# A change to a kernel

A Trainium2 kernel in raw Bass. Each change is traced through the code before it is run; then its result is given, and at the end why.

## The inputs

From the reference program:

~~~python
D_MODEL = 1024
BATCH = 1
SEQ = 256
DEPTH = 2
CHUNK = 64
Q_BLOCK = 128
HEAD_DIM = 64
N_HEADS_DIFF = 4
N_HEADS_SB = 4
N_HEADS_FOX = 4
DIFF_VDIM = 2 * HEAD_DIM
WIDTH_DIFF = N_HEADS_DIFF * DIFF_VDIM
WIDTH_SB = N_HEADS_SB * HEAD_DIM
WIDTH_FOX = N_HEADS_FOX * HEAD_DIM
N_BRANCH = 3
ROPE_THETA = 10000.0
N_EXPERTS = 8
TOP_K = 2
D_FF = 3584
ALPHA = (2 * DEPTH) ** 0.25
BETA = (8 * DEPTH) ** -0.25
N_DENSE = (DEPTH + 1) // 2
N_MOE = DEPTH // 2
SPLIT_SIZES = (
    N_HEADS_DIFF * 2 * HEAD_DIM,
    N_HEADS_DIFF * 2 * HEAD_DIM,
    WIDTH_DIFF,
    WIDTH_SB, WIDTH_SB, WIDTH_SB,
    WIDTH_FOX, WIDTH_FOX, WIDTH_FOX,
    N_HEADS_FOX,
    N_BRANCH * D_MODEL,
)
N_IN = sum(SPLIT_SIZES)
kernel_name = "hybrid_diff_stickbreak_fox_moe_deepnorm"
~~~

The reference program's inputs, by name, type and shape:

~~~text
x: float32 [1, 256, 1024]
ln_in_g: float32 [1024]
ln_in_b: float32 [1024]
w_in: float32 [2, 1024, 6148]
b_forget: float32 [2, 4]
lam_q1: float32 [2, 64]
lam_k1: float32 [2, 64]
lam_q2: float32 [2, 64]
lam_k2: float32 [2, 64]
diff_norm_g: float32 [2, 128]
w_up_diff: float32 [2, 512, 1024]
w_up_sb: float32 [2, 256, 1024]
w_up_fox: float32 [2, 256, 1024]
w_out: float32 [2, 1024, 1024]
ln_mix_g: float32 [2, 1024]
ln_mix_b: float32 [2, 1024]
ln_ffn_g: float32 [2, 1024]
ln_ffn_b: float32 [2, 1024]
w_gate_dense: float32 [1, 1024, 3584]
w_up_dense: float32 [1, 1024, 3584]
w_down_dense: float32 [1, 3584, 1024]
w_router: float32 [1, 1024, 8]
b_router: float32 [1, 8]
w_gate_moe: float32 [1, 8, 1024, 3584]
w_up_moe: float32 [1, 8, 1024, 3584]
w_down_moe: float32 [1, 8, 3584, 1024]
~~~

## The kernel

This version passes the check below. Parts that the changes do not touch are left out, as marked.

~~~python
import math
from collections import namedtuple
from contextlib import ExitStack
import numpy as np
import concourse.bass as bass
from concourse import mybir
F32 = mybir.dt.float32
F32R = mybir.dt.float32r
I32 = mybir.dt.int32
ALU = mybir.AluOpType
ACT = mybir.ActivationFunctionType
AX = mybir.AxisListType.X
P = 128
D = 1024
SEQ = 256
DEPTH = 2
TILES = SEQ // P
KT = D // P
CHUNK = 64
HD = 64
N_EXP = 8
D_FF = 3584
FC = D_FF // 512
# ... lines 24 to 28 left out
MIX_UNITS, ITEM_UNITS = 36, 42
MIX_BASE = [0, MIX_UNITS + ITEM_UNITS]
DENSE_BASE = MIX_UNITS
MOE_BASE = 2 * MIX_UNITS + ITEM_UNITS
U_F, U_GATE, U_UP, U_OUT = 12, 14, 26, 32
SLOTS_A, SLOTS = 7, 16
LOOP_SLOTS = 14
HRING, MOE_HRING = 4, 3
# ... lines 37 to 45 stand in the diff
OVER, TWICE = 5, 2 * N_EXP
# ... lines 47 to 53 stand in the diff
BANK = [2, 2, 4, 2, 4, 2]
Q_BLK = {"diff": 0, "sb": 8, "fox": 12}
K_BLK = {"diff": 4, "sb": 10, "fox": 14}
CAT_OFF = {"diff": 0, "sb": 512, "fox": 768}
# ... lines 58 to 99 left out
    half = HD // 2
# ... lines 101 to 107 left out
def mixer_stream(w_in, w_up_diff, w_up_sb, w_up_fox, w_out):
    stream = np.zeros((DEPTH, MIX_UNITS, P, 2048), w_in.dtype)
    def put(k, w, r0, r1, c0, c1):
        part = w[:, r0:r1, c0:c1].reshape(DEPTH, -1, P, c1 - c0).transpose(0, 2, 1, 3)
# ... lines 112 to 124 left out
def item_stream(w_gate, w_up, w_down):
    n = w_gate.shape[0]
    stream = np.empty((n + 1, ITEM_UNITS, P, 2048), w_gate.dtype)
    for f in range(FC):
        k = 6 * f - 2 if f else 0
        for j, w in enumerate((w_gate, w_up)):
            part = w[0, :, 512 * f:512 * f + 512].reshape(2, 4, P, 512).transpose(0, 2, 1, 3)
            stream[0, k + 2 * j:k + 2 * j + 2] = part.reshape(2, P, 2048)
        k = 6 * f + 8 if f < FC - 1 else ITEM_UNITS - 2
        part = w_down[0, 512 * f:512 * f + 512, :].reshape(2, 2, P, D).transpose(0, 2, 1, 3)
        stream[0, k:k + 2] = part.reshape(2, P, 2048)
    def experts(rows, k0, w0, source, layout):
        for g in range(4):
            width, units = layout.width[g], layout.units[g]
            m = source.stop - source.start
            for k, w in ((layout.gate[g], w_gate), (layout.up[g], w_up)):
                part = w[source, :, w0:w0 + width].reshape(m, units, KT // units, P, width)
                stream[rows, k0 + k:k0 + k + units] = part.transpose(0, 1, 3, 2, 4).reshape(m, units, P, 2048)
            k = k0 + layout.down[g]
            part = w_down[source, w0:w0 + width, :].reshape(m, units, 2, P, D)
# ... lines 145 to 160 stand in the diff
    _before = [x for x in range(_g) if slot_of(x) == slot_of(_g)][-1:]
# ... lines 162 to 177 stand in the diff
          ln_mix, ln_ffn, w_router, b_router, w_item, out):
    with ExitStack() as ctx:
        cursor = [18 * 1024]
        def at(name, shape, dt, offset):
            return nc.alloc_sbuf_tensor_at(name, shape, dt, offset=offset)
        def size(shape):
            return (int(np.prod(shape[1:])) * 4 + 31) // 32 * 32
        def place(name, shape, dt=F32):
            offset = cursor[0]
            cursor[0] += size(shape)
            return at(name, shape, dt, offset)
# ... lines 189 to 196 stand in the diff
        act_at = cursor[0]
        act_hi = place("act_hi", [P, KT, SEQ], F32R)
        act_lo = place("act_lo", [P, KT, SEQ], F32R)
        cat = place("cat", [P, TILES, D])
        small = place("small", [P, 64])
        f_hi = place("f_hi", [P, 2, 4 * NF], F32R)
        cst_at = cursor[0]
        cst = place("cst", [P, N_CONST])
        shared_at = (cst_at + COLS["mfox"][0] * 4 + 31) // 32 * 32
        small_mix = place("small_mix", [P, SMALL_MIX])
        p_at = cursor[0]
# ... lines 208 to 214 left out
        v_sb = place("v_sb", [P, TILES, D])
        gates_at = cursor[0]
        gates = place("gates", [P, TILES, 3, D])
        assert cursor[0] <= top, cursor[0]
        q_stage = at("q_stage", [P, 2, TILES, 512], F32, p_at)
        ln_gb = at("ln_gb", [P, 2, D], F32, p_at)
        hd_hi = at("hd_hi", [P, KT, SEQ], F32R, qkT_at)
        hd_lo = at("hd_lo", [P, KT, SEQ], F32R, qkT_at + KT * SEQ * 4)
        cursor[0] = gates_at
        d_sig = place("d_sig", [P, TILES, 512])
        d_hid = place("d_hid", [P, TILES, 512])
# ... lines 226 to 233 stand in the diff
        x_rt = at("x_rt", [P, KT, SEQ], F32, act_at)
        cursor[0] = act_at
        x_hi = place("x_hi", [P, KT, P], F32R)
        x_lo = place("x_lo", [P, KT, P], F32R)
        hidT_at = cursor[0]
        hid_hi = place("hid_hi", [P, KT, P], F32R)
        hid_lo = place("hid_lo", [P, KT, P], F32R)
        hidT = at("hidT", [P, 4, P], F32, hidT_at)
        cursor[0] = shared_at
        rt = place("rt", [P, RT])
        sig = place("sig", [P, 1024])
        hid_at = cursor[0]
        hid = place("hid", [P, 1024])
        d_at = cursor[0]
        d_hi = place("d_hi", [P, D], F32R)
        d_lo = at("d_lo", [P, D], F32R, hid_at)
        prod = at("prod", [P, 5 * OVER * TWICE], F32, d_at)
        scat = place("scat", [P, TILES, P], F32R)
        gath = place("gath", [P, TILES, P])
# ... lines 253 to 266 stand in the diff
            a, b = COLS[name]
            return cst[:, a:b]
        ident = c("ident")
        iota = c("iota")
# ... lines 271 to 317 left out
        ahead = by_tile(N_EXP)
# ... lines 319 to 322 left out
        key = route(N_EXP)
        rank = route(N_EXP)
        at_pos = route(N_EXP * N_EXP).rearrange("p (a b) -> p a b", a=N_EXP)
        vals = route(6 * N_EXP).rearrange("p (r e) -> p r e", r=6)
        rkm = vals[:, 0:2, :]
        cwe = vals[:, 2:4, :]
        cnt = vals[:, 5, :]
# ... lines 330 to 332 left out
        ftab = tab[:, 4, :]
# ... lines 334 to 339 left out
        pair_gt, pair_eq = (prod[:, 128 * k:128 * k + 128].rearrange("p (t a b) -> p t a b", t=TILES, a=N_EXP) for k in range(2))
        assert rused[0] <= RT, rused[0]
        itab = ctx.enter_context(nc.sbuf_tensor("itab", [P, 16], I32))
        w_rt = ctx.enter_context(nc.sbuf_tensor("w_rt", [P, KT, N_EXP], F32))
# ... lines 344 to 350 stand in the diff
        s_cst = sem("const_loaded")
        s_par = sem("params_loaded")
        s_x = [sem(f"x_loaded_{t}") for t in range(TILES)]
# ... lines 354 to 407 left out
        s_tab = sem("items_listed")
# ... lines 409 to 426 left out
        s_dch = sem("vector_chain")
# ... lines 428 to 432 left out
        def hold(eng, semaphore, value):
            eng.wait_ge(semaphore, value)
            eng.sem_inc(s_passed, 1)
        FIRST_BANKS = (4, 5)
# ... lines 437 to 442 stand in the diff
                self.big = BIG[i]
                self.n = i if turn is None else turn + i
# ... lines 445 to 451 stand in the diff
            def unit(self, k):
# ... lines 453 to 461 stand in the diff
                return HI_BEFORE[self.at + k] + 1
            def next_banks(self):
                return (0, 1) if self.big else (1, 3)
            def next_split(self):
                return Item(self.n + 1) if not self.big and self.x_big() else None
            def split_from(self):
                return 3 if self.turn is None and self.n and Item(self.n - 1).next_split() else 0
            def next_col(self):
                return SEQUENCE[self.n + 1][1] if self.turn is None else self.col + 1
            def x_big(self):
                return self.turn is None and BIG[self.n + 1]
# ... lines 473 to 493 left out
        @block.sync
        def _(sp):
            def load(g, src):
# ... lines 497 to 507 stand in the diff
            sp.dma_start(ln_gb[:], ln_in.rearrange("(o m) d -> o m d", o=1).to_broadcast([P, 2, D])).then_inc(s_gbf, 16)
            sp.dma_start(ident, consts[:, 0:P]).then_inc(s_id, 16)
            first_load(0)
            sp.dma_start(h[:, 1, :], x[0, P:2 * P]).then_inc(s_x[1], 16)
            for k in range(1, 4):
                first_load(k)
            sp.dma_start(cst[:, P:N_CONST], consts[:, P:N_CONST]).then_inc(s_cst, 16)
            for l in range(DEPTH):
                for k in range(0 if l else 4, MIX_UNITS):
# ... lines 517 to 544 stand in the diff
                    sp.wait_ge(s_h, norm_done(2 * DEPTH, t, half))
                    sp.dma_start(out[0, t * P:t * P + P, cols], h[:, t, cols]).then_inc(s_out, 16)
            sp.wait_ge(s_out, 16 * 2 * TILES)
        @block.gpsimd
        def _(pool):
            pool.dma_start(lamq, lam_qk.rearrange("(o l) m d -> o l m d", o=1).to_broadcast([P, DEPTH, 4, HD])).then_inc(s_par, 16)
            for l in range(DEPTH):
                pool.dma_start(bfc[:, l:l + 1], b_forget[l:l + 1].rearrange("o f -> f o")).then_inc(s_par, 16)
            pool.dma_start(diffg2, diff_g.rearrange("(o l) f -> o l f", o=1).to_broadcast([P, DEPTH, P])).then_inc(s_par, 16)
            pool.dma_start(b_rt, b_router.to_broadcast([P, N_EXP])).then_inc(s_par, 16)
            pool.dma_start(w_rt[:], w_router[0].rearrange("(k p) e -> p k e", p=P)).then_inc(s_par, 16)
            for l in range(DEPTH):
                pool.wait_ge(s_tpl, l * 16 + 8)
                pool.dma_start(ln_gb[:], ln_mix[l:l + 1].to_broadcast([P, 2, D])).then_inc(s_gb, 16)
                pool.wait_ge(s_gm, l * 6 + 2)
                for t in range(TILES):
                    nc.gpsimd.tensor_tensor(cat[:, t, 0:512], gates[:, t, 0, 0:512], gates[:, t, 1, 0:512], ALU.add).then_inc(s_pch, 1)
                if l == 0:
                    pool.wait_ge(s_lnd, 2)
                    pool.dma_start(ln_gb[:], ln_ffn[l:l + 1].to_broadcast([P, 2, D])).then_inc(s_gb, 16)
            pool.wait_ge(s_used, LOOP_BASE)
            pool.dma_start(ln_gb_last[:], ln_ffn[DEPTH - 1:DEPTH].to_broadcast([P, 2, D])).then_inc(s_gbl, 16)
        @block.scalar
        def _(act):
            link_count = [0]
            def link(ins):
                link_count[0] += 1
                ins.then_inc(s_ach, 1)
# ... lines 573 to 579 stand in the diff
            seeds = [0]
            def root(n):
                seeds[0] += 1
                act.wait_ge(s_rv, seeds[0])
# ... lines 584 to 597 left out
            def mixer(l):
# ... lines 599 to 613 left out
                for cc in range(6):
                    split(nb + 2 * cc + 3, words(2 * cc + 3))
                    split(nb + 2 * cc + 4, words(2 * cc + 4))
                    if cc >= 2:
                        act.wait_ge(s_used, nb + (2 * cc + 2))
# ... lines 619 to 640 left out
                def gates_copy(g):
                    act.wait_ge(s_used, nb + (U_GATE + 2 * g + 2))
# ... lines 643 to 675 left out
                def heads_copy(g):
                    kind, t = GROUPS[g]
                    width = 512 if kind == "diff" else 256
# ... lines 679 to 712 left out
                for cc in range(2):
                    split(nb + U_UP + 3 + cc, words(U_UP + 3 + cc))
                    for t in range(TILES):
                        part = gates[:, t, :, 512 * cc:512 * cc + 512]
                        nc.scalar.activation(part, part, ACT.Sigmoid).then_inc(s_sg, 1)
                ahead = 1 if l == 0 else 0
# ... lines 719 to 737 left out
            def dense():
# ... lines 739 to 741 left out
                def sigmoid(f):
                    act.wait_ge(s_used, DENSE_BASE + (6 * f if f else 2))
# ... lines 744 to 770 left out
            def copy_down_hi(it):
                act.wait_ge(s_used, it.unit(it.size))
# ... lines 773 to 783 left out
                                             ACT.Copy).then_inc(s_xh, 1)
            def item(it, before=None, split_from=0):
                def splits(first, last, of=it):
                    for k in range(first, last + 1):
# ... lines 788 to 794 stand in the diff
                    act.wait_ge(s_used, it.unit(it.of.gate[g] + it.of.units[g]))
                    if g:
                        act.wait_ge(s_hd, it.n * 4 + g)
                    if it.big:
                        n = it.of.width[g]
                        nc.scalar.activation(sig[:, 0:n], sums(0, n), ACT.Sigmoid).then_inc(s_sig, 1)
                    else:
                        n = it.of.width[g] // 2
                        nc.scalar.activation(sig[:, 0:n], ps[:, 0, 0:n], ACT.Sigmoid).then_inc(s_sig, 1)
                def hidden_copy(g):
                    act.wait_ge(s_tr, it.n * 4 + (g + 1))
                    n = it.of.width[g] // P
                    if it.big:
                        nc.scalar.activation(hid_hi[:, 0:n, :].rearrange("p b n -> p (b n)"), sums(6, n * P), ACT.Copy).then_inc(s_th, 1)
# ... lines 809 to 815 stand in the diff
                splits(3, ahead[0])
                sigmoid(0)
                splits(ahead[0] + 1, ahead[1])
                hidden_copy(0)
# ... lines 820 to 822 left out
                splits(ahead[1] + 1, ahead[2])
                sigmoid(1)
                splits(ahead[2] + 1, ahead[3])
# ... lines 826 to 868 left out
        def _(dve):
            link_count = [0]
            def link(ins):
                link_count[0] += 1
                ins.then_inc(s_dch, 1)
                dve.wait_ge(s_dch, link_count[0])
            def split(g, n=2048):
                slot = slot_of(g)
# ... lines 877 to 890 left out
            def normalise(src, t, gb):
                link(nc.vector.bn_aggr(mv[:, t, :], bst[:, t].rearrange("p c m -> p (c m)")))
                nc.vector.tensor_scalar(rv[:, 0:1], mv[:, t, 1:2], 1e-5, None, ALU.add).then_inc(s_rv, 1)
# ... lines 894 to 899 left out
                for cols in halves:
                    nc.vector.scalar_tensor_tensor(h[:, t, cols], h[:, t, cols], rn[:, 0:1], gb[:, 1, cols],
                                                   ALU.mult, ALU.add).then_inc(s_h, 1)
# ... lines 903 to 929 left out
            def transposed_lo(job, hi, lo, steps=range(4), layout=JOB):
                for step in steps:
                    t, half, bank = layout[step]
                    dve.wait_ge(s_tph, job * 4 + (step + 1))
                    part = (slice(None), slice(4 * half, 4 * half + 4), slice(t * P, t * P + P))
                    nc.vector.tensor_tensor(lo[part], ps[:, bank, :].rearrange("p (k n) -> p k n", k=4),
                                            hi[part].bitcast(F32), ALU.subtract).then_inc(s_tpl, 1)
            def mixer(l):
# ... lines 938 to 940 left out
                def rope(cc):
                    dve.wait_ge(s_used, nb + (2 * cc + 2))
                    for t in range(TILES):
                        src = ps[:, 2 * cc + t, :].rearrange("p (m h d) -> p m h d", m=8, h=2)
# ... lines 945 to 953 left out
                        nc.vector.tensor_tensor(q_stage[:, cc, t, :], q_stage[:, cc, t, :],
                                                sb_tmp[:, 512 * (t % 2):512 * (t % 2) + 512], ALU.add).then_inc(s_rope, 1)
# ... lines 956 to 963 left out
                pairs = lamq[:, l].rearrange("p (m two) d -> p m two d", two=2)
                link(nc.vector.tensor_tensor(lprod, pairs[:, :, 0, :], pairs[:, :, 1, :], ALU.mult))
                nc.vector.tensor_reduce(lam_s, lprod, AX, ALU.add).then_inc(s_lam, 1)
                nc.vector.tensor_scalar(diffg, diffg2[:, l, :], 1.0 - LAM_INIT[l], None, ALU.mult)
                dve.wait_ge(s_used, nb + (U_F + 2))
                nc.vector.tensor_scalar(f_x, ps[0:NF, 6, 0:SEQ], bfc[:, l:l + 1], None, ALU.add).then_inc(s_fx, 1)
                dve.wait_ge(s_fln, l + 1)
                link(nc.vector.scalar_tensor_tensor(f_l, f_x, 0.0, f_l, ALU.min, ALU.subtract))
                nc.vector.tensor_tensor_scan(f_row, f_l, f_l, 0.0, ALU.add, ALU.min).then_inc(s_Fr, 1)
# ... lines 973 to 975 left out
                def group_first(g):
# ... lines 977 to 990 left out
                    if kind == "sb":
# ... lines 992 to 1003 left out
                        nc.vector.tensor_tensor(u3, u3, mask3, ALU.add).then_inc(s_ei, 1)
# ... lines 1005 to 1034 left out
                def rms(g, meanwhile=None):
# ... lines 1036 to 1041 left out
                    nc.vector.tensor_scalar(rv[:, 0:4], rv[:, 0:4], 1.0 / P, 1e-6, ALU.mult, ALU.add).then_inc(s_rv, 1)
# ... lines 1043 to 1046 left out
                    nc.vector.tensor_tensor(o3, o3, diffg.unsqueeze(1).to_broadcast([P, 4, P]), ALU.mult).then_inc(s_rms, 1)
# ... lines 1048 to 1066 left out
                def gated(cc, b):
                    dve.wait_ge(s_used, nb + (U_UP + 3 * cc + b + 1))
# ... lines 1069 to 1077 left out
                for t in range(TILES):
                    dve.wait_ge(s_pch, l * 2 + (t + 1))
                    m = cat[:, t, 0:512]
                    nc.vector.tensor_tensor(m, m, gates[:, t, 2, 0:512], ALU.add).then_inc(s_mrg, 1)
# ... lines 1082 to 1088 left out
                for t in range(TILES):
                    m = cat[:, t, 512:1024]
                    nc.vector.tensor_tensor(m, gates[:, t, 0, 512:1024], gates[:, t, 1, 512:1024], ALU.add).then_inc(s_half, 1)
                for t in range(TILES):
                    m = cat[:, t, 512:1024]
                    dve.wait_ge(s_half, l * 2 + (t + 1))
                    nc.vector.tensor_tensor(m, m, gates[:, t, 2, 512:1024], ALU.add).then_inc(s_mrg, 1)
# ... lines 1096 to 1098 left out
                ahead = 1 if l == 0 else 0
# ... lines 1100 to 1115 left out
            def dense():
# ... lines 1117 to 1119 left out
                def gate_silu(f):
                    dve.wait_ge(s_dsig, f + 1)
                    nc.vector.tensor_tensor(d_sig[:], ps[:, 0:2, :], d_sig[:], ALU.mult).then_inc(s_dgs, 1)
                def hidden(f):
                    dve.wait_ge(s_used, DENSE_BASE + (6 * f + 2 if f else 4))
# ... lines 1125 to 1127 left out
                    nc.vector.tensor_tensor(d_hid[:], ps[:, 2:4, :], d_sig[:], ALU.mult).then_inc(s_dhd, 1)
# ... lines 1129 to 1162 left out
            def add_item(n, col):
                dve.wait_ge(s_res, 1)
                for q, bank in enumerate(SCATTER_BANKS):
# ... lines 1166 to 1168 left out
                    nc.vector.scalar_tensor_tensor(part_y, ps[:, bank, :], col(t), part_y,
                                                   ALU.mult, ALU.add).then_inc(s_ac, 1)
# ... lines 1171 to 1183 left out
            def item(it, before=None, split_from=0, lists=None):
                def splits(first, last, of=it):
                    for k in range(first, last + 1):
                        if of is None or not of.big:
                            return
                        slot = slot_of(of.at + k)
                        dve.wait_ge(s_hi, of.split(k) + 1)
                        nc.vector.tensor_tensor(w_lo(slot), raw(slot), w_hi[:, of.hi_slot(k), :].bitcast(F32),
                                                ALU.subtract).then_inc(s_lo, 1)
                def gate_silu(g):
                    dve.wait_ge(s_sig, it.n * 4 + (g + 1))
                    if it.big:
                        n = it.of.width[g]
                        nc.vector.tensor_tensor(sig[:, 0:n], sums(0, n), sig[:, 0:n], ALU.mult).then_inc(s_gs, 1)
                    else:
                        n = it.of.width[g] // 2
                        nc.vector.tensor_tensor(sig[:, 0:n], ps[:, 0, 0:n], sig[:, 0:n], ALU.mult).then_inc(s_gs, 1)
                def hidden(g):
                    dve.wait_ge(s_used, it.unit(it.of.up[g] + it.of.units[g]))
                    dve.wait_ge(s_gs, it.n * 4 + (g + 1))
                    dve.wait_ge(s_tr, it.n * 4 + g)
                    if it.big:
                        n = it.of.width[g]
                        nc.vector.tensor_tensor(hid[:, 0:n], sums(2, n), sig[:, 0:n], ALU.mult).then_inc(s_hd, 1)
                    else:
                        n = it.of.width[g] // 2
                        nc.vector.tensor_tensor(hid[:, 0:n], ps[:, 2, 0:n], sig[:, 0:n], ALU.mult).then_inc(s_hd, 1)
                def hidden_lo(g):
                    if it.big:
                        n = it.of.width[g] // P
                        dve.wait_ge(s_th, it.n * 4 + (g + 1))
# ... lines 1215 to 1241 stand in the diff
                dve.wait_ge(s_sT, it.n + 1)
                gather_matrix(column(item_rk, it.next_col()), it.x_big())
                if not it.big:
                    dve.wait_ge(s_sTe, it.n + 1)
                    nc.vector.memset(ps[64:128, 4, :], 0.0)
                    nc.vector.memset(ps[0:64, 5, :], 0.0).then_inc(s_zr, 1)
# ... lines 1248 to 1259 stand in the diff
                splits_to(11)
                gate_silu(2)
                splits_to(12)
                hidden(2)
# ... lines 1264 to 1298 left out
            e88 = [P, N_EXP, N_EXP]
# ... lines 1300 to 1308 left out
            link(nc.vector.tensor_tensor(pair_eq, pair_eq, lower, ALU.mult))
            link(nc.vector.tensor_tensor(pair_gt, pair_gt, pair_eq, ALU.add))
            link(nc.vector.tensor_reduce(ahead, pair_gt, AX, ALU.add))
            link(nc.vector.tensor_scalar(sel, ahead, 1.5, None, ALU.is_lt))
            dve.sem_inc(s_sel, 1)
            link(nc.vector.tensor_scalar(oh1, ahead, 0.0, None, ALU.is_equal))
            link(nc.vector.tensor_tensor(oh2, sel, oh1, ALU.subtract))
            link(nc.vector.tensor_tensor(ahead, oh2, oh1, ALU.subtract))
            link(nc.vector.tensor_tensor(ahead, ahead, logits, ALU.mult))
            nc.vector.tensor_reduce(dd.rearrange("p t e -> p (t e)"), ahead, AX, ALU.add).then_inc(s_rd, 1)
# ... lines 1319 to 1326 stand in the diff
                dve.wait_ge(s_re, 1)
                link(nc.vector.tensor_scalar(w1, ee, 1.0, None, ALU.add))
                link(nc.vector.reciprocal(w1, w1))
                link(nc.vector.tensor_tensor(w2, w1, ee, ALU.mult))
# ... lines 1331 to 1349 stand in the diff
                nc.vector.tensor_tensor(ov2.rearrange("p (i e) -> p i e", i=2), ov.unsqueeze(1).to_broadcast(e28), caps, ALU.is_gt)
                halves = over_vals.rearrange("p r (i e) -> p r i e", i=2)
                nc.vector.tensor_tensor(halves[:, 0:2], item_rk[:, :, 0:N_EXP].unsqueeze(2).to_broadcast([P, 2, 2, N_EXP]),
                                        caps.unsqueeze(1).to_broadcast([P, 2, 2, N_EXP]), ALU.subtract)
                link(nc.vector.tensor_copy(halves[:, 2:5], tab[:, 2:5, 0:N_EXP].unsqueeze(2).to_broadcast([P, 3, 2, N_EXP])))
                link(nc.vector.tensor_tensor_scan(inc, ov2, ov2, 0.0, ALU.add, ALU.max))
                link(nc.vector.tensor_tensor(exc, inc, ov2, ALU.subtract))
            def overflow_items():
                o4 = [P, OVER, TWICE]
                link(nc.vector.tensor_tensor(osel, exc.unsqueeze(1).to_broadcast(o4), c("overj").unsqueeze(2).to_broadcast(o4), ALU.is_equal))
                link(nc.vector.tensor_tensor(osel, osel, ov2.unsqueeze(1).to_broadcast(o4), ALU.mult))
                o5 = [P, 5, OVER, TWICE]
                each = prod[:, 0:5 * OVER * TWICE].rearrange("p (r a b) -> p r a b", r=5, a=OVER)
                link(nc.vector.tensor_tensor(each, osel.unsqueeze(1).to_broadcast(o5), over_vals.unsqueeze(2).to_broadcast(o5), ALU.mult))
# ... lines 1364 to 1370 stand in the diff
            n_loop = dve.value_load(itab[0:1, 0:1], min_val=1, max_val=1 + OVER)
            with dve.Fori(0, n_loop) as j:
                item(Item(STATIC_ITEMS, j), Item(STATIC_ITEMS - 1, j))
            last = Item(STATIC_ITEMS - 1, n_loop)
# ... lines 1375 to 1380 left out
        def _(pe):
# ... lines 1382 to 1387 left out
            def unit(g, banks, kts, width, hi, lo, first, last):
# ... lines 1389 to 1391 left out
                ins.then_inc(s_used, 1)
# ... lines 1393 to 1399 left out
            def transposes(wait, src, steps=range(4), layout=JOB):
# ... lines 1401 to 1412 left out
            def first_units(norm, turned, g, layout=JOB):
                for t in range(TILES):
                    turn_norm(norm, t, layout)
                    for hk in range(2):
# ... lines 1417 to 1420 left out
                        if t == TILES - 1:
                            ins.then_inc(s_used, 1)
            def mixer(l):
# ... lines 1424 to 1433 left out
                def unit_pair(cc, parts_of):
# ... lines 1435 to 1447 left out
                    ins.then_inc(s_used, 2)
# ... lines 1449 to 1467 left out
                for hk in range(2):
# ... lines 1469 to 1475 left out
                    ins.then_inc(s_used, 1)
# ... lines 1477 to 1519 left out
                def heads(g):
                    kind, t = GROUPS[g]
                    pe.wait_ge(s_wte, l * ROUNDS + (ROUNDS_BEFORE[g] + t + 1))
                    width = P if kind == "diff" else HD
# ... lines 1524 to 1579 left out
                for b in range(3):
                    up_tile(0, b, 0).then_inc(s_used, 1)
                for b in range(3):
# ... lines 1583 to 1588 left out
                    ins.then_inc(s_used, 1)
# ... lines 1590 to 1599 left out
                unit_tile(g, 1, 3, range(0, 4), 512, act_hi, act_lo, True, False).then_inc(s_used, 1)
                pe.wait_ge(s_tpl, l * 16 + 12)
                for t in range(TILES):
                    for cc in range(2):
# ... lines 1604 to 1607 left out
                        ins.then_inc(s_used if t else s_y, 1)
            def dense():
# ... lines 1610 to 1622 left out
                def down_unit(f, u, tiles):
# ... lines 1624 to 1635 left out
                    if tiles[-1] == TILES - 1:
                        ins.then_inc(s_used, 1)
# ... lines 1638 to 1653 left out
                before, last = FC - 2, FC - 1
# ... lines 1655 to 1664 left out
            def gather(n, big, banks):
                pe.wait_ge(s_S, n + 1)
                width = P if big else 64
# ... lines 1668 to 1682 left out
            def item(it, before=None):
                def project(g, first, bank, second_half=None):
                    units, width = it.of.units[g], it.of.width[g]
                    n, cols = KT // units, min(512, width)
                    for u in range(units):
                        if second_half and 2 * u == units:
                            second_half(1)
                        k = first + u
                        slot = slot_of(it.at + k)
                        if it.big:
# ... lines 1693 to 1699 stand in the diff
                                for b in range(width // cols):
                                    o = j * width + cols * b
                                    ins = product(ps[:, bank + b, 0:cols], x_hi[:, kt, :], x_lo[:, kt, :],
                                                  wh[:, o:o + cols], wl[:, o:o + cols], kt == 0, kt == KT - 1)
                            else:
                                for b in range(2):
                                    o = j * width + width // 2 * b
                                    ins = nc.tensor.matmul(ps[64 * b:64 * b + 64, bank, 0:width // 2], x_small[:, kt, :],
                                                           raw(slot)[:, o:o + width // 2], start=kt == 0, stop=kt == KT - 1)
                        ins.then_inc(s_used, 1)
# ... lines 1710 to 1714 left out
                def down(g):
# ... lines 1716 to 1719 left out
                    blocks = 2 * it.of.units[g]
                    for u in range(it.of.units[g]):
                        k = it.of.down[g] + u
                        slot = slot_of(it.at + k)
                        if it.big:
# ... lines 1725 to 1731 stand in the diff
                            for half in range(2):
                                o = 1024 * j + 512 * half
                                if it.big:
                                    ins = product(ps[:, 4 + half, :], hid_hi[:, b, :], hid_lo[:, b, :],
                                                  wh[:, o:o + 512], wl[:, o:o + 512], first, last)
                                else:
                                    a = b // (blocks // 2) * 64
                                    ins = nc.tensor.matmul(ps[64 * half:64 * half + 64, 4 + half, :],
                                                           hidT[:, b % (blocks // 2), a:a + 64], raw(slot)[:, o:o + 512],
                                                           start=first, stop=last)
                        ins.then_inc(s_used, 1)
# ... lines 1743 to 1746 left out
                first = before is None
# ... lines 1748 to 1845 left out
~~~

## The check

Each version is built for the chip and then run in the instruction-level simulator with its race detector on. The run must end, and the outputs must be finite and agree with the reference within bounds. A version can fail by a data race, a semaphore race, a deadlock, NaN or inf, wrong values, a read of memory that it has not written, or a refusal by the build. The simulator fills memory that was never written with NaN and refuses most reads of bytes that still belong to an earlier tile.

## Change 1, to the kernel above

~~~diff
--- before.py
+++ after.py
@@ -37,9 +37,10 @@
 KIND = "BSSBSBSS"
 POS_RANK = [0, 7, 6, 1, 5, 2, 4, 3]
 CAP = {"B": 128, "S": 64}
-SEQUENCE = [("H", 0), ("S", 1), ("H", 0), ("S", 2), ("B", 3), ("S", 4), ("B", 5), ("S", 6), ("S", 7)]
+SEQUENCE = [("F", 0), ("S", 1), ("G", 0), ("S", 2), ("B", 3), ("S", 4), ("B", 5), ("S", 6), ("S", 7)]
 STATIC_ITEMS = len(SEQUENCE) - 1
-ITEM_SIZE = {"H": ITEM_UNITS // 2, "B": ITEM_UNITS, "S": ITEM_UNITS}
+ITEM_SIZE = {"F": 18, "G": 24, "B": ITEM_UNITS, "S": ITEM_UNITS}
+SIZE_OF = [ITEM_SIZE[k] for k, _ in SEQUENCE]
 ITEM_AT = [MOE_BASE + sum(ITEM_SIZE[k] for k, _ in SEQUENCE[:i]) for i in range(len(SEQUENCE))]
 LOOP_BASE = ITEM_AT[STATIC_ITEMS]
 HALVES = 1 + N_EXP
@@ -47,7 +48,9 @@
 POSITIONS = 8 + OVER
 Groups = namedtuple("Groups", "width units gate up down")
 WHOLE = Groups([1024, 1024, 1024, 512], [4, 4, 4, 2], [0, 8, 20, 32], [4, 12, 24, 34], [16, 28, 36, 40])
-HALF = Groups([512, 512, 512, 256], [2, 2, 2, 1], [0, 4, 10, 16], [2, 6, 12, 17], [8, 14, 18, 20])
+FORE = Groups([512, 512, 256, 256], [2, 2, 1, 1], [0, 4, 10, 14], [2, 6, 11, 15], [8, 12, 16, 17])
+REST = Groups([512, 512, 512, 512], [2, 2, 2, 2], [0, 4, 10, 16], [2, 6, 12, 18], [8, 14, 20, 22])
+LAYOUT = {"F": FORE, "G": REST, "B": WHOLE, "S": WHOLE}
 SMALL_MIX = 1920
 RT = 824
 GROUPS = [("diff", 1), ("sb", 1), ("fox", 1), ("diff", 0), ("sb", 0), ("fox", 0)]
@@ -145,16 +148,17 @@
             stream[rows, k:k + units] = part.transpose(0, 1, 3, 2, 4).reshape(m, units, P, 2048)
             w0 += width
     experts(slice(1, n), 0, 0, slice(1, n), WHOLE)
-    for i in range(2):
-        experts(slice(HALVES, HALVES + 1), ITEM_UNITS // 2 * i, D_FF // 2 * i, slice(1, 2), HALF)
-    return stream
+    experts(slice(HALVES, HALVES + 1), 0, 0, slice(1, 2), FORE)
+    experts(slice(HALVES, HALVES + 1), ITEM_SIZE["F"], sum(FORE.width), slice(1, 2), REST)
+    pairs = stream.reshape(n + 1, ITEM_UNITS // 2, 2, P, 2048).transpose(0, 1, 3, 2, 4)
+    return pairs.reshape(n + 1, ITEM_UNITS // 2, P, 4096)
 def slot_of(g):
     if g < MOE_BASE:
         return g % SLOTS_A
     if g >= LOOP_BASE:
         g = LOOP_BASE - SLOTS + (g - LOOP_BASE) % LOOP_SLOTS
     k = (g - MOE_BASE) % SLOTS
-    return (MOE_BASE + k) % SLOTS_A if k < SLOTS_A else k
+    return (MOE_BASE + k) % 8 if k < 8 else k
 SLOT_USES = {}
 PREVIOUS_IN_SLOT = {}
 for _g in range(LOOP_BASE + ITEM_UNITS):
@@ -162,16 +166,20 @@
     PREVIOUS_IN_SLOT[_g] = _before[0] if _before else None
     SLOT_USES[_g] = 1 + (SLOT_USES[_before[0]] if _before else 0)
 USES_PER_ITEM = ITEM_UNITS // LOOP_SLOTS
+PAIR_USES = {}
+for _g in range(MOE_BASE, LOOP_BASE + ITEM_UNITS, 2):
+    PAIR_USES[_g] = PAIR_USES[_g + 1] = 1 + sum(slot_of(x) == slot_of(_g) for x in range(MOE_BASE, _g, 2))
 SPLIT_UNITS = [g for g in range(LOOP_BASE + ITEM_UNITS)
                if g < MOE_BASE or SEQUENCE[max(i for i, a in enumerate(ITEM_AT) if a <= g)][0] != "S"]
 SPLIT_INDEX = {_g: _q for _q, _g in enumerate(SPLIT_UNITS)}
 F_PART = {_b + U_F + _hk: _hk for _b in MIX_BASE for _hk in range(2)}
 FULL_UNITS = [g for g in SPLIT_UNITS if g not in F_PART]
 FULL_MIX = MOE_BASE - len(F_PART)
-HI_SLOT = {_g: _q % HRING if _g < MOE_BASE else (_q - FULL_MIX + FULL_MIX % HRING) % MOE_HRING
+HI_SLOT = {_g: _q % HRING if _g < MOE_BASE else (2, 3, 1)[(_q - FULL_MIX) % MOE_HRING]
            for _q, _g in enumerate(FULL_UNITS)}
 HI_BEFORE = {_g: ([x for x in FULL_UNITS[:_q] if HI_SLOT[x] == HI_SLOT[_g]] or [None])[-1]
              for _q, _g in enumerate(FULL_UNITS)}
+HI_LAST = [max(x for x in FULL_UNITS if x < MOE_BASE and HI_SLOT[x] == s) for s in range(HRING)]
 for _g, _hk in F_PART.items():
     HI_BEFORE[_g] = ([x for x in F_PART if x < _g and F_PART[x] == _hk] or [None])[-1]
 def build(nc, x, consts, ln_in, w_mix, b_forget, lam_qk, diff_g,
@@ -189,8 +197,9 @@
         top = 229344
         ring_b_at = (top - (SLOTS - SLOTS_A - 1) * 8192) // 64 * 64
         ring_a_at = cursor[0]
-        raw_a = place("raw_a", [P, SLOTS_A, 2048])
-        lo_a = at("lo_a", [P, SLOTS_A, 2048], F32R, ring_a_at)
+        cursor[0] += SLOTS_A * 8192
+        raw_a = at("raw_a", [P, SLOTS_A + 1, 2048], F32, ring_a_at)
+        lo_a = at("lo_a", [P, SLOTS_A + 1, 2048], F32R, ring_a_at)
         w_hi_at = cursor[0]
         w_hi = place("w_hi", [P, HRING, 2048], F32R)
         h = place("h", [P, TILES, D])
@@ -226,8 +235,6 @@
         dhid_hi = place("dhid_hi", [P, 2, TILES, 4, P], F32R)
         dhid_lo = place("dhid_lo", [P, 2, TILES, 4, P], F32R)
         assert cursor[0] <= gates_at + TILES * 3 * D * 4
-        raw_w = at("raw_w", [P, 2048], F32, w_hi_at + MOE_HRING * 8192)
-        lo_w = at("lo_w", [P, 2048], F32R, w_hi_at + MOE_HRING * 8192)
         ln_gb_last = at("ln_gb_last", [P, 2, D], F32, w_hi_at)
         raw_b = at("raw_b", [P, SLOTS - SLOTS_A - 1, 2048], F32, ring_b_at)
         lo_b = at("lo_b", [P, SLOTS - SLOTS_A - 1, 2048], F32R, ring_b_at)
@@ -253,14 +260,15 @@
         x_small = at("x_small", [P, KT, 64], F32, cst_at + COLS["tri"][0] * 4)
         assert cursor[0] <= ring_b_at, (cursor[0], ring_b_at)
         assert ln_at + 8192 <= ring_b_at + 8192, (ln_at, ring_b_at)
+        def place_in_b(slot):
+            return 14 - slot + 2 * (slot % 2)
         def raw(slot):
-            if slot == SLOTS_A:
-                return raw_w[:]
-            return raw_a[:, slot, :] if slot < SLOTS_A else raw_b[:, SLOTS - 1 - slot, :]
+            return raw_a[:, slot, :] if slot <= SLOTS_A else raw_b[:, place_in_b(slot), :]
+        def raw_pair(slot):
+            both = raw_a[:, slot:slot + 2, :] if slot <= SLOTS_A else raw_b[:, place_in_b(slot):place_in_b(slot) + 2, :]
+            return both.rearrange("p a n -> p (a n)")
         def w_lo(slot):
-            if slot == SLOTS_A:
-                return lo_w[:]
-            return lo_a[:, slot, :] if slot < SLOTS_A else lo_b[:, SLOTS - 1 - slot, :]
+            return lo_a[:, slot, :] if slot <= SLOTS_A else lo_b[:, place_in_b(slot), :]
         def w_upper(g):
             return f_hi[:, F_PART[g], :] if g in F_PART else w_hi[:, HI_SLOT[g], :]
         def c(name):
@@ -344,7 +352,9 @@
         ps = ctx.enter_context(nc.psum_tensor("ps", [P, 8, 512], F32))
         def sem(name):
             return ctx.enter_context(nc.semaphore(name))
-        s_raw = [sem(f"raw_loaded_{s}") for s in range(SLOTS)]
+        s_raw = [sem(f"raw_loaded_{s}") for s in range(SLOTS_A)]
+        s_pair = [sem(f"pair_loaded_{s}") for s in range(SLOTS // 2)]
+        s_last = sem("last_unit_loaded")
         s_hi = sem("hi_split")
         s_lo = sem("lo_split")
         s_used = sem("unit_used")
@@ -437,6 +447,10 @@
         BIG = [k != "S" for k, _ in SEQUENCE]
         def bigs_before(i):
             return sum(BIG[:i])
+        def arrival(g):
+            if g < MOE_BASE:
+                return s_raw[slot_of(g)], 16 * SLOT_USES[g]
+            return s_pair[slot_of(g) // 2], 16 * PAIR_USES[g]
         class Item:
             def __init__(self, i, turn=None):
                 self.turn = turn
@@ -445,7 +459,7 @@
                 kind, position = SEQUENCE[i]
                 self.col = position if turn is None else turn + position
                 self.size = ITEM_SIZE[kind]
-                self.of = HALF if kind == "H" else WHOLE
+                self.of = LAYOUT[kind]
                 self.bigs = bigs_before(i)
                 self.smalls = i - self.bigs if turn is None else turn + (i - self.bigs)
                 self.at = ITEM_AT[i]
@@ -453,9 +467,13 @@
                 return self.at + k if self.turn is None else self.turn * ITEM_UNITS + (self.at + k)
             def split(self, k):
                 return SPLIT_INDEX[self.at + k]
-            def loads(self, k):
-                n = SLOT_USES[self.at + k]
-                return 16 * n if self.turn is None else self.turn * (16 * USES_PER_ITEM) + 16 * n
+            def arrival(self, k):
+                semaphore, n = arrival(self.at + k)
+                if self.turn is None:
+                    return semaphore, n
+                if k == ITEM_UNITS - 1:
+                    return s_last, self.turn * 16 + 16
+                return semaphore, self.turn * (16 * USES_PER_ITEM) + n
             def hi_slot(self, k):
                 return HI_SLOT[self.at + k]
             def hi_free(self, k):
@@ -497,11 +515,18 @@
                 slot, before = slot_of(g), PREVIOUS_IN_SLOT[g]
                 if before is not None:
                     sp.wait_ge(s_used, before + 1)
-                elif slot >= SLOTS_A:
+                sp.dma_start(raw(slot)[:, 0:src.shape[-1]], src).then_inc(s_raw[slot], 16)
+            def load_pair(g, src):
+                slot, before = slot_of(g), PREVIOUS_IN_SLOT[g + 1]
+                if before is not None:
+                    sp.wait_ge(s_used, before + 1)
+                elif slot <= SLOTS_A:
+                    sp.wait_ge(s_used, HI_LAST[0] + 1)
+                else:
                     sp.wait_ge(s_used, MOE_BASE)
-                    if slot == SLOTS - 1:
+                    if slot == SLOTS - 2:
                         sp.wait_ge(s_lnd, 2 * DEPTH)
-                sp.dma_start(raw(slot)[:, 0:src.shape[-1]], src).then_inc(s_raw[slot], 16)
+                sp.dma_start(raw_pair(slot), src).then_inc(s_pair[slot // 2], 16)
             def first_load(k):
                 load(k, w_mix[0, k, :, 0:mix_words(k)])
             sp.dma_start(h[:, 0, :], x[0, 0:P]).then_inc(s_x[0], 16)
@@ -517,28 +542,34 @@
                     load(MIX_BASE[l] + k, w_mix[l, k, :, 0:mix_words(k)])
                 if l == 0:
                     for k in range(ITEM_UNITS):
-                        load(DENSE_BASE + k, w_item[0, k])
-            def half(i, first):
-                for k in range(ITEM_SIZE["H"]):
-                    load(ITEM_AT[i] + k, w_item[HALVES, first + k])
-            half(0, 0)
+                        load(DENSE_BASE + k, w_item[0, k // 2, :, k % 2 * 2048:k % 2 * 2048 + 2048])
+            def part(i, first):
+                for k in range(0, SIZE_OF[i], 2):
+                    load_pair(ITEM_AT[i] + k, w_item[HALVES, (first + k) // 2])
+            part(0, 0)
             hold(sp, s_tab, 1)
             for i in range(1, STATIC_ITEMS):
                 kind, col = SEQUENCE[i]
-                if kind == "H":
-                    half(i, ITEM_SIZE["H"])
+                if kind == "G":
+                    part(i, ITEM_SIZE["F"])
                     continue
                 e = sp.value_load(itab[0:1, col:col + 1], min_val=0, max_val=N_EXP - 1)
-                for k in range(ITEM_UNITS):
-                    load(ITEM_AT[i] + k, w_item[bass.ds(e + 1, 1), k].rearrange("a p n -> p (a n)"))
+                for k in range(0, ITEM_UNITS, 2):
+                    load_pair(ITEM_AT[i] + k, w_item[bass.ds(e + 1, 1), k // 2].rearrange("a p n -> p (a n)"))
             hold(sp, s_tab, 2)
             n = sp.value_load(itab[0:1, 0:1], min_val=1, max_val=1 + OVER)
             with sp.Fori(0, n) as j:
                 e = sp.value_load(itab[0:1, bass.ds(j + SEQUENCE[STATIC_ITEMS][1], 1)], min_val=0, max_val=N_EXP - 1)
-                for k in range(ITEM_UNITS):
+                for k in range(0, ITEM_UNITS - 2, 2):
                     slot = slot_of(LOOP_BASE + k)
-                    hold(sp, s_used, j * ITEM_UNITS + (LOOP_BASE + k - LOOP_SLOTS + 1))
-                    sp.dma_start(raw(slot), w_item[bass.ds(e + 1, 1), k].rearrange("a p n -> p (a n)")).then_inc(s_raw[slot], 16)
+                    hold(sp, s_used, j * ITEM_UNITS + (LOOP_BASE + k + 1 - LOOP_SLOTS + 1))
+                    sp.dma_start(raw_pair(slot), w_item[bass.ds(e + 1, 1), k // 2].rearrange("a p n -> p (a n)")).then_inc(s_pair[slot // 2], 16)
+                k = ITEM_UNITS - 2
+                slot = slot_of(LOOP_BASE + k)
+                hold(sp, s_used, j * ITEM_UNITS + (LOOP_BASE + k + 1 - LOOP_SLOTS + 1))
+                for half, landed in enumerate((s_pair[slot // 2], s_last)):
+                    src = w_item[bass.ds(e + 1, 1), k // 2, :, 2048 * half:2048 * half + 2048]
+                    sp.dma_start(raw(slot + half), src.rearrange("a p n -> p (a n)")).then_inc(landed, 16)
             for t in range(TILES):
                 for half in range(2):
                     cols = slice(512 * half, 512 * half + 512)
@@ -573,7 +604,7 @@
                 act.wait_ge(s_ach, link_count[0])
             def split(g, n=2048):
                 slot = slot_of(g)
-                act.wait_ge(s_raw[slot], 16 * SLOT_USES[g])
+                act.wait_ge(*arrival(g))
                 if HI_BEFORE[g] is not None:
                     act.wait_ge(s_used, HI_BEFORE[g] + 1)
                 nc.scalar.activation(w_upper(g)[:, 0:n], raw(slot)[:, 0:n], ACT.Copy).then_inc(s_hi, 1)
@@ -788,7 +819,7 @@
                         if of is None or not of.big:
                             return
                         slot = slot_of(of.at + k)
-                        act.wait_ge(s_raw[slot], of.loads(k))
+                        act.wait_ge(*of.arrival(k))
                         act.wait_ge(s_used, of.hi_free(k))
                         nc.scalar.activation(w_hi[:, of.hi_slot(k), :], raw(slot), ACT.Copy).then_inc(s_hi, 1)
                 def sigmoid(g):
@@ -809,7 +840,8 @@
                     else:
                         nc.scalar.activation(hidT[:, 0:n // 2, :].rearrange("p b n -> p (b n)"),
                                              ps[:, 6, 0:n // 2 * P], ACT.Copy).then_inc(s_th, 1)
-                ahead = [6, 14, 15, 22, 26, 34, 36, 41] if it.of is WHOLE else [4, 8, 9, 12, 14, 18, 19, 20]
+                ahead = {"W": [6, 14, 15, 22, 26, 34, 36, 41], "F": [4, 8, 9, 12, 13, 16, 17, 17],
+                         "G": [4, 8, 9, 12, 14, 18, 20, 23]}["F" if it.of is FORE else "G" if it.of is REST else "W"]
                 splits(split_from, 2)
                 if before is not None:
                     copy_down_hi(before)
@@ -1215,27 +1247,29 @@
                         nc.vector.tensor_tensor(hid_lo[:, 0:n, :].rearrange("p b n -> p (b n)"),
                                                 sums(6, n * P),
                                                 hid_hi[:, 0:n, :].rearrange("p b n -> p (b n)").bitcast(F32), ALU.subtract).then_inc(s_tl, 1)
-                ahead = ([5, 6, 8, 10, 11, 14, 15, 16, 18, 19, 22, 26, 30, 34, 36, 38, 41] if it.of is WHOLE else
-                         [3, 4, 5, 6, 7, 8, 9, 10, 10, 11, 12, 14, 16, 18, 19, 20, 20])
+                ahead = {"W": [5, 6, 8, 10, 11, 14, 15, 16, 18, 19, 22, 26, 30, 34, 36, 38, 41],
+                         "F": [3, 4, 5, 6, 7, 8, 9, 10, 10, 11, 12, 13, 14, 16, 17, 17, 17],
+                         "G": [3, 4, 5, 6, 7, 8, 9, 10, 10, 11, 12, 14, 16, 18, 20, 22, 23],
+                         }["F" if it.of is FORE else "G" if it.of is REST else "W"]
                 def splits_to(m):
                     splits(ahead[m - 1] + 1 if m else 3, ahead[m])
                 splits(split_from, 2)
                 if before is not None:
                     copy_down_lo(before)
                 splits_to(0)
-                if lists:
+                if lists and lists[0]:
                     lists[0]()
                 splits_to(1)
                 gate_silu(0)
                 if before is not None:
                     add_item(before.n, column(item_cw, before.col))
                 splits_to(2)
-                if lists:
+                if lists and lists[1]:
                     lists[1]()
                 splits_to(3)
                 hidden(0)
                 splits_to(4)
-                if lists:
+                if lists and lists[2]:
                     lists[2]()
                 splits_to(5)
                 hidden_lo(0)
@@ -1248,12 +1282,12 @@
                 splits_to(6)
                 gate_silu(1)
                 splits_to(7)
-                if lists:
+                if lists and lists[3]:
                     lists[3]()
                 splits_to(8)
                 hidden(1)
                 splits_to(9)
-                if lists:
+                if lists and lists[4]:
                     lists[4]()
                 splits_to(10)
                 hidden_lo(1)
@@ -1319,8 +1353,22 @@
             dve.wait_ge(s_rk, 1)
             link(nc.vector.tensor_tensor(rkm, ps[:, 6, 0:TILES * N_EXP].rearrange("p (t e) -> p t e", t=TILES), sel, ALU.mult))
             gather_matrix(lambda t: rkm[:, t, 0:1], True)
-            nc.vector.tensor_copy(cnt, ps[:, 7, 0:N_EXP])
+            link(nc.vector.tensor_copy(cnt, ps[:, 7, 0:N_EXP]))
+            def positions():
+                link(nc.vector.scalar_tensor_tensor(key, cnt, 8.0, c("tie"), ALU.mult, ALU.add))
+                pair = prod[:, 0:64].rearrange("p (a b) -> p a b", a=N_EXP)
+                link(nc.vector.tensor_tensor(pair, key.unsqueeze(1).to_broadcast(e88), key.unsqueeze(2).to_broadcast(e88), ALU.is_gt))
+                link(nc.vector.tensor_reduce(rank, pair, AX, ALU.add))
+                link(nc.vector.tensor_tensor(at_pos, rank.unsqueeze(1).to_broadcast(e88),
+                                             c("posrank").unsqueeze(2).to_broadcast(e88), ALU.is_equal))
+            def numbers():
+                each = prod[:, 0:N_EXP * N_EXP].rearrange("p (a b) -> p a b", a=N_EXP)
+                link(nc.vector.tensor_tensor(each, at_pos, vals[:, 4, :].unsqueeze(1).to_broadcast(e88), ALU.mult))
+                link(nc.vector.tensor_reduce(ftab[:, 0:N_EXP], each, AX, ALU.add))
+                nc.vector.tensor_copy(itab[:, 1:N_EXP], ftab[:, 1:N_EXP]).then_inc(s_tab, 1)
             split(MOE_BASE + 1)
+            positions()
+            numbers()
             tokens_lo(0, FIRST_BANKS)
             split(MOE_BASE + 2)
             def weights():
@@ -1331,19 +1379,11 @@
                 nc.vector.tensor_tensor(oh1, oh1, wide(w1), ALU.mult)
                 link(nc.vector.tensor_tensor(oh2, oh2, wide(w2), ALU.mult))
                 link(nc.vector.tensor_tensor(cwe, oh1, oh2, ALU.add))
-            def positions():
-                link(nc.vector.scalar_tensor_tensor(key, cnt, 8.0, c("tie"), ALU.mult, ALU.add))
-                pair = prod[:, 0:64].rearrange("p (a b) -> p a b", a=N_EXP)
-                link(nc.vector.tensor_tensor(pair, key.unsqueeze(1).to_broadcast(e88), key.unsqueeze(2).to_broadcast(e88), ALU.is_gt))
-                link(nc.vector.tensor_reduce(rank, pair, AX, ALU.add))
-                link(nc.vector.tensor_tensor(at_pos, rank.unsqueeze(1).to_broadcast(e88),
-                                             c("posrank").unsqueeze(2).to_broadcast(e88), ALU.is_equal))
             def by_position():
                 e688 = [P, 6, N_EXP, N_EXP]
                 each = prod[:, 0:6 * N_EXP * N_EXP].rearrange("p (r a b) -> p r a b", r=6, a=N_EXP)
                 link(nc.vector.tensor_tensor(each, at_pos.unsqueeze(1).to_broadcast(e688), vals.unsqueeze(2).to_broadcast(e688), ALU.mult))
                 link(nc.vector.tensor_reduce(tab[:, :, 0:N_EXP], each, AX, ALU.add))
-                nc.vector.tensor_copy(itab[:, 1:N_EXP], ftab[:, 1:N_EXP]).then_inc(s_tab, 1)
             def overflow():
                 e28 = [P, 2, N_EXP]
                 caps = c("caps").rearrange("p (i e) -> p i e", i=2)
@@ -1364,7 +1404,7 @@
                 link(nc.vector.tensor_reduce(tab[:, 0:5, N_EXP:POSITIONS], each, AX, ALU.add))
                 link(nc.vector.tensor_copy(itab[:, N_EXP:POSITIONS + 1], ftab[:, N_EXP:POSITIONS + 1]))
                 nc.vector.tensor_scalar(itab[:, 0:1], inc[:, TWICE - 1:TWICE], 1.0, None, ALU.add).then_inc(s_tab, 1)
-            item(Item(0), None, 3, (weights, positions, by_position, overflow, overflow_items))
+            item(Item(0), None, 3, (weights, None, by_position, overflow, overflow_items))
             for i in range(1, STATIC_ITEMS):
                 item(Item(i), Item(i - 1), Item(i).split_from())
             hold(dve, s_tab, 2)
@@ -1693,7 +1733,7 @@
                             pe.wait_ge(s_lo, it.split(k) + 1)
                             wh, wl = w_hi[:, it.hi_slot(k), :], w_lo(slot)
                         else:
-                            pe.wait_ge(s_raw[slot], it.loads(k))
+                            pe.wait_ge(*it.arrival(k))
                         for j in range(n):
                             kt = u * n + j
                             if it.big:
@@ -1725,7 +1765,7 @@
                             pe.wait_ge(s_lo, it.split(k) + 1)
                             wh, wl = w_hi[:, it.hi_slot(k), :], w_lo(slot)
                         else:
-                            pe.wait_ge(s_raw[slot], it.loads(k))
+                            pe.wait_ge(*it.arrival(k))
                         for j in range(2):
                             b = 2 * u + j
                             first, last = g + b == 0, g == 3 and b == blocks - 1
~~~

### Trace

1. Hunks in order.
- `SEQUENCE`, `ITEM_SIZE`, `LAYOUT`: the two 21-unit halves become F (18 units) and G (24).
- Packing: `w_item` becomes (n+1, 21, P, 4096).
- `slot_of`: MoE k<8 map modulo 8. New `PAIR_USES`, `HI_LAST`; MoE hi slots are 2, 3, 1.
- SBUF: `raw_a`/`lo_a` get an eighth slot over `w_hi` slot 0; `raw_w` goes; ring B is reordered by `place_in_b`.
- Semaphores: 16 `s_raw` become 7 + 8 `s_pair` + `s_last`, again 16. `arrival` replaces `loads`.
- SP: pair loads; the loop's last pair is two DMAs.
- ACT and DVE: `ahead` tables for F and G.
- DVE: `positions` and a new `numbers` run before item 0; `lists[1]` is None; `cnt` is linked.
- PE: waits through `it.arrival`.

2. Layouts. FORE: widths 512+512+256+256 = 1536; gates 0-1, 4-5, 10, 14; ups 2-3, 6-7, 11, 15; downs 8-9, 12-13, 16, 17. That is 0..17, each once. REST: 4×512 = 2048; gates 0-1, 4-5, 10-11, 16-17; ups 2-3, 6-7, 12-13, 18-19; downs 8-9, 14-15, 20-21, 22-23: 24 units. 1536+2048 = 3584 = D_FF, and the second call starts at `sum(FORE.width)`, row unit 18. Width 256 gives 8·256 = 2048 words in one unit. Issue order of groups matches old HALF and WHOLE.

3. DRAM view. `transpose(0, 1, 3, 2, 4)` puts both units of a pair side by side per partition. Dense reads `k // 2, :, k % 2 * 2048...`, the right half. G reads `(18 + k) // 2`, starting at pair 9. Every ITEM_AT is even: 114, 132, 174, 198, 240, 282, 324, 366, 408. Pairs therefore never straddle items.

4. Slots. 114 % 8 = 2, so k = 0..7 gives 2,3,4,5,6,7,0,1; pairs start even. Ring B: slots 8,9→6,7; 10,11→4,5; 12,13→2,3; 14,15→0,1, ascending in each pair. `raw_pair` is contiguous.

5. Are the first MoE loads safe over mixer units? Units 107..113 hold slots 2,3,4,5,6,0,1.
- Pair 114 waits for 108, pair 116 for 110, pair 120 for 113; each covers its lower neighbour.
- Pair 118 takes slots 6 and 7. Slot 7 has no predecessor, so it waits `HI_LAST[0] + 1`. Four F units are excluded, so unit 113 has q=109 (slot 1) and 112 has slot 0. The wait is s_used ≥ 113, covering unit 111 in slot 6 and unit 112 in `w_hi` slot 0.
- Slot 7 starts at ring_a_at + 57344, exactly `w_hi_at`.
- Slots 8..15 wait for MOE_BASE. Ring place 0, where the assert admits the ln buffer, now belongs to pair 14, and `if slot == SLOTS - 2` carries the s_lnd wait. Layer 1's norm precedes MoE, so this wait makes no cycle.

6. Does an MoE hi split hit slot 0? `(2, 3, 1)[...]` never yields 0. Unit 114 follows 110, 115 follows 111, 116 follows 113; `HI_BEFORE` is computed from `HI_SLOT`, so the waits match.

7. `ln_gb_last` lies on `w_hi` slot 0, now raw slot 7. Could the loop still load there? LOOP_BASE = 408, and loop k runs over 6..15, 0..3, that is slots 0, 1, 8..15, 2..5. Slots 6 and 7 are absent. The last slot-7 unit is 407 (293 % 16 = 5), and Pool waits s_used ≥ 408. The overlap is ordered.

8. Pair counts. In the static part pair 130 has slot 2, second use, value 32. Later pairs wait for g+1-16, so an earlier load on that semaphore was consumed. The Trainium skill's DMA page says two DMAs in flight on one semaphore can satisfy each other's wait; this reuse order prevents it. In the loop every pair slot recurs 3 times per 42 units, and `turn * 48 + n` fits.

9. The last loop pair: k=40 is r=12, slots 4 and 5. The first half increments s_pair[2], keeping three increments per turn; the second increments `s_last`, awaited at `turn * 16 + 16` for k = 41 alone. One hold covers both: turn 0 demands 408+41-14+1 = 436, so unit 435 is used. For k=0, turn 0, the hold is 396, past the needed unit 393. For k=12 it is 408, which covers unit 405. Next turn adds 42. No load waits on a unit at or after its own, so no cycle.

10. Split lookahead with three hi slots: split k needs unit k-3 used.
- ACT F: 4,8,9,12,13,16,17,17 needs 1,5,6,9,10,13,14,14: ends of gate0, gate1, first up1, down0, gate2, down1, gate3, gate3. HALF's points were the same through gate3, and its last was later.
- ACT G: 14,18,20,23 needs 11 (gate2), 15 (down1), 17 (gate3), 20 (first down2). WHOLE's 41 needs 38, also within down2.
- DVE F: 13,14,16,17 needs 10, 11, 13, 14: gate2, up2, down1, gate3, matching HALF. G: 20,22,23 needs 17, 19, 20: gate3, up3, down2, like WHOLE's 36,38,41.
The ACT tail is left out, but each count falls where the passing tables put it.

11. Small item before a big one: pair 176/177 waits for 161, item 1's k=29. It used to be k=28; both lie in down1 (28..31), with the same prerequisites.

12. Moved routing code. `cnt` is now linked before `key` reads it. `positions` links every step; `prod[:, 0:64]` was already in use by `pair_gt`, and each reuse follows a linked read. `numbers` reads `vals[:, 4, :]`. Who writes it? Everything on DVE from the rank wait to old `by_position` is printed and does not write row 4, except inside helpers; the writer lies in left-out lines, most plausibly earlier. `ftab` is linked before the itab copy.

13. `by_position` later rewrites tab row 4 with the same values. The itab copy read it earlier on DVE, with linked operations in between; the Trainium skill's PSUM page calls this queue strict FIFO. SP reads columns 1..6 after s_tab ≥ 1; `overflow_items` writes only columns 0 and 8 up. s_tab still totals 2, both from DVE in order.

14. `lists[1]` is guarded by `if lists and lists[1]`. The method `arrival` calls the enclosing function, not itself. `hold` now increments s_passed 21 times per loop trip instead of 42; no printed wait reads it, and left-out lines cannot be checked.

15. No fault follows from the printed lines. The riskiest new access is raw slot 7 over `w_hi` slot 0, closed by `sp.wait_ge(s_used, HI_LAST[0] + 1)` and by the loop avoiding slots 6 and 7. What remains is the hidden writer of vals row 4 and hidden uses of old names. The forecast is a pass.

Verdict before the run: it passes the check (chance of passing: 84 in 100).

### Result

The version passed the check. It also gave the right result on a Trainium2 chip.

## Why change 1 passed

A near version failed with a data race:

~~~text
RaceCondition: Single-core race (core 0)
READ(rt_84) without proper synchronization with prior op WRITE(rt_84) which is DVE instruction #519, but this READ is only synchronized with DVE instructions through #516.
Prior Instruction I-3904 : DVE TensorCopy out=[dt.float32@rt_84_set+208:[[824, 128], [1, 8]]] in=[dt.float32@ps_set+3584:[[4096, 128], [1, 8]]] 
[cut]
~~~

From that version to this one:

~~~diff
--- before.py
+++ after.py
@@ -1354,5 +1354,5 @@
             link(nc.vector.tensor_tensor(rkm, ps[:, 6, 0:TILES * N_EXP].rearrange("p (t e) -> p t e", t=TILES), sel, ALU.mult))
             gather_matrix(lambda t: rkm[:, t, 0:1], True)
-            nc.vector.tensor_copy(cnt, ps[:, 7, 0:N_EXP])
+            link(nc.vector.tensor_copy(cnt, ps[:, 7, 0:N_EXP]))
             def positions():
                 link(nc.vector.scalar_tensor_tensor(key, cnt, 8.0, c("tie"), ALU.mult, ALU.add))
~~~

The riskiest place is `cnt`, whose reader moved closer to its writer. `positions()` used to run as `lists[1]` inside item 0, after `weights`. The links there, such as `link(nc.vector.tensor_scalar(w1, ee, 1.0, None, ALU.add))`, waited on later Vector instructions and so covered the unlinked copy into `cnt`.

Now `positions()` runs straight after `split(MOE_BASE + 1)`, and its first instruction reads `cnt`. What keeps it right is `link(nc.vector.tensor_copy(cnt, ps[:, 7, 0:N_EXP]))`, whose increment and wait on `s_dch` finish the copy first.

The near version lacked only that `link`. Its message names the write: a TensorCopy from ps+3584 (7 × 512, so bank 7) of eight words, as Vector instruction #519. The unnamed reader is synchronised only through #516; it is likely the `scalar_tensor_tensor` into `key`.

The deciding rule: the checker accepts a Vector read of Vector's own output only after a semaphore wait or an explicit drain that reaches the write. The Trainium skill's VectorE page says that the DRAIN after every DVE op does not make such a read safe, but it measured one intervening operation removing the stale read. The split between, whose body is partly left out, may be one; the near version's effect on a chip is not run.

The trace in hindsight. Step 12 decided it: "`cnt` is now linked before `key` reads it" is the line whose absence failed the near version. Step 15 ranked raw slot 7 above it as the riskiest access; the wait quoted there is real, and the recount gives s_used ≥ 113. Step 12 guessed at the writer of `vals[:, 4, :]`, step 10 left part of the ACT tail unseen, and step 14 could not check unprinted uses of `s_passed`. The passes in the simulator and on the chip settle these doubts for the inputs run.

To carry over. When a Vector consumer is moved ahead of linked operations, check that a wait or an explicit drain ahead of it still covers its producer, because links in the instructions it jumped over may have been covering an unlinked write.
